# A change to a kernel

A Trainium2 kernel in Tile for eight cores. Each change is traced through the code before it is run; then its result is given, and at the end why.

## The inputs

From the reference program:

~~~python
D_MODEL = 2048
BATCH = 1
SEQ = 256
DEPTH = 1
CHUNK = 64
EPS = 1e-6
NEG_INF = -1e30
GMLP_BLOCK = 128
GMLP_GROUPS = 8
GMLP_WIDTH = 1024
GMLP_GROUP_DIM = GMLP_WIDTH // GMLP_GROUPS
ATT_HEADS = 16
ATT_HEAD_DIM = 64
ATT_WIDTH = ATT_HEADS * ATT_HEAD_DIM
LEFT_CHUNKS = 8
BAND = LEFT_CHUNKS + 1
MAX_REL = 256
N_BRANCH = 2
IN_COLS = 2 * GMLP_WIDTH + 3 * ATT_WIDTH + N_BRANCH * D_MODEL
N_GROUPS = 4
EXPERTS_PER_GROUP = 8
TOP_K = 2
D_EXPERT = 512
N_MOD = 6
kernel_name = 'hybrid_gmlp_bandattn_hmoe_adaln'
_drawn_inputs = setup_float32
def setup_float32(seed: int = 0) -> dict:
    key = jax.random.key(0)
    ks = jax.random.split(key, 24)
    f32 = jnp.float32
    L, D = DEPTH, D_MODEL
    def nrm(k, shape, scale):
        return jax.random.normal(k, shape, f32) * scale
    return {
        'x': nrm(ks[0], (BATCH, SEQ, D), 1.0),
        'c': nrm(ks[1], (BATCH, D), 1.0),
        'ada_w': nrm(ks[2], (L, D, N_MOD * D), 0.5 * D ** -0.5),
        'ada_b': nrm(ks[3], (L, N_MOD * D), 0.02),
        'norm1_g': 1.0 + nrm(ks[4], (L, D), 0.1),
        'w_in': nrm(ks[5], (L, D, IN_COLS), D ** -0.5),
        'gmlp_ln_g': 1.0 + nrm(ks[6], (L, GMLP_WIDTH), 0.1),
        'gmlp_ln_b': nrm(ks[7], (L, GMLP_WIDTH), 0.02),
        'gmlp_w_s': nrm(ks[8], (L, GMLP_GROUPS, GMLP_BLOCK, GMLP_BLOCK), GMLP_BLOCK ** -0.5),
        'gmlp_b_s': 1.0 + nrm(ks[9], (L, GMLP_GROUPS, GMLP_BLOCK), 0.1),
        'rel_bias': nrm(ks[10], (L, ATT_HEADS, 2 * MAX_REL + 1), 0.5),
        'w_branch_a': nrm(ks[11], (L, GMLP_WIDTH, D), GMLP_WIDTH ** -0.5),
        'w_branch_b': nrm(ks[12], (L, ATT_WIDTH, D), ATT_WIDTH ** -0.5),
        'w_out': nrm(ks[13], (L, D, D), D ** -0.5),
        'norm2_g': 1.0 + nrm(ks[14], (L, D), 0.1),
        'w_group': nrm(ks[15], (L, D, N_GROUPS), D ** -0.5),
        'w_expert': nrm(ks[16], (L, N_GROUPS, D, EXPERTS_PER_GROUP), D ** -0.5),
        'w1': nrm(ks[17], (L, N_GROUPS, EXPERTS_PER_GROUP, D, D_EXPERT), D ** -0.5),
        'w3': nrm(ks[18], (L, N_GROUPS, EXPERTS_PER_GROUP, D, D_EXPERT), D ** -0.5),
        'w2': nrm(ks[19], (L, N_GROUPS, EXPERTS_PER_GROUP, D_EXPERT, D), D_EXPERT ** -0.5),
        'final_g': 1.0 + nrm(ks[20], (D,), 0.1),
    }
def setup_float32(seed=0):
    import zlib
    import numpy as np
    out = dict(_drawn_inputs(seed))
    spreads = {}
    factors = {'ada_b': 2.756,
     'gmlp_ln_g': 4.019,
     'gmlp_ln_b': 30.306,
     'gmlp_b_s': 4.245,
     'rel_bias': 3.328}
    for name, (base, spread) in spreads.items():
        noise = np.random.default_rng([zlib.crc32(name.encode()), seed]).standard_normal(out[name].shape)
        drawn = base * np.exp(spread * noise) if base else spread * noise
        out[name] = jnp.asarray(drawn.astype(out[name].dtype))
    for name, factor in factors.items():
        out[name] = (out[name] * factor).astype(out[name].dtype)
    return out
def setup_inputs():
    return {k: jnp.asarray(v).astype(jnp.bfloat16) for k, v in setup_float32(0).items()}
~~~

## The kernel

This version passes the check below.

~~~python
import contextlib
import concourse.bass as bass
from concourse import mybir
from concourse.masks import make_identity
G = [list(range(8))]
F32 = mybir.dt.float32
BF = mybir.dt.bfloat16
ALU = mybir.AluOpType
AF = mybir.ActivationFunctionType
AX = mybir.AxisListType
EPS = 1e-6
DEPTH = 3
BUFS = 25
CAP = 128
WIN = 80
NEG = -1e30
def input_shard_spec():
    ax = ("core_a", "core_b", "hbm")
    pair = ("core_a", "core_b")
    return {
        "c": (None, ax),
        "ada_w": (None, ax, None),
        "norm2_g": (None, ax),
        "gmlp_ln_g": (None, pair),
        "gmlp_ln_b": (None, pair),
        "gmlp_w_s": (None, pair, None, None),
        "gmlp_b_s": (None, pair, None),
        "rel_bias": (None, pair, None),
        "w_branch_a": (None, None, ax),
        "w_branch_b": (None, None, ax),
        "w_out": (None, None, ax),
        "w_group": (None, ax, None),
        "w_expert": (None, None, ax, None),
        "w1": (None, None, ax, None, None),
        "w3": (None, None, ax, None, None),
        "w2": (None, None, ax, None, None),
        "final_g": (ax,),
    }
class Stream:
    def __init__(self, tc, pool, bufs):
        self.tc, self.nc, self.pool, self.bufs = tc, tc.nc, pool, bufs
        self.srcs, self.tiles, self.used, self.gone, self.dmas = [], [], 0, set(), []
    def load(self, dst, src):
        d = self.nc.sync.dma_start(out=dst, in_=src)
        if len(self.dmas) >= DEPTH:
            self.tc.add_manual_dep(d.ins, self.dmas[-DEPTH].ins.name, mybir.DependencyInfo(mybir.DependencyClass.Sync, mybir.DependencyReason.DATA), reason="queue depth")
        self.dmas.append(d)
    def add(self, shape, src, cut=1):
        self.srcs.append((shape, src, cut))
        return len(self.srcs) - 1
    def pump(self):
        while len(self.tiles) < len(self.srcs) and len(self.tiles) < self.used + self.bufs:
            shape, src, cut = self.srcs[len(self.tiles)]
            t = self.pool.tile(shape, BF, name=f"w{len(self.tiles)}", tag="w")
            n = shape[1] // cut
            for i in range(cut):
                sl = slice(i * n, (i + 1) * n)
                self.load(t[:, sl], src[:, sl])
            self.tiles.append(t)
    def get(self, i):
        assert i < len(self.tiles), (i, len(self.tiles))
        return self.tiles[i]
    def done(self, i):
        self.gone.add(i)
        while self.used in self.gone:
            self.used += 1
        self.pump()
def kernel(tc, ins, outs):
    nc = tc.nc
    out = outs[0]
    pid = nc.sync.partition_id()
    pv = nc.vector.partition_id()
    V, A, P_, GP = nc.vector, nc.scalar, nc.tensor, nc.gpsimd
    ET = mybir.EngineType
    with contextlib.ExitStack() as st:
        wpool = st.enter_context(tc.tile_pool(name="w", bufs=BUFS))
        sb = st.enter_context(tc.tile_pool(name="sb", bufs=1))
        ps = st.enter_context(tc.tile_pool(name="ps", bufs=8, space=bass.MemoryType.PSUM))
        st.enter_context(tc.manual_schedule(engines={ET.SP, ET.PE, ET.DVE, ET.Activation}))
        def T(shape, dt=F32, name=None, bufs=1, tag=None):
            return sb.tile(shape, dt, name=name, tag=tag or name, bufs=bufs)
        def PS(shape, dt=F32, name="p"):
            return ps.tile(shape, dt, name=name, tag="ps")
        def xchg(dst, src, name, rearrange=None):
            with tc.collective(replica_groups=G, shared_outs=[dst], sems=1, stream=name) as cc:
                (recv,) = cc.sems
                kw = {"rearrange": "R p S f -> S p R f"} if rearrange else {"repeat": "R p f -> S p R f"}
                cc.remote_dma_broadcast_einops(dst, src, remote_sem=recv, **kw)
                cc.wait_inc(recv, 16, acquire=[dst])
        ws = Stream(tc, wpool, BUFS)
        x, ada, win = ins["x"], ins["ada_w"], ins["w_in"]
        xt = T([128, 2, 2048], BF, "xt", tag="b8", bufs=3)
        for tt in range(2):
            ws.load(xt[:, tt, :], x[0, tt * 128:(tt + 1) * 128, :])
        def adat(i):
            return ws.add([128, 2, 1024], ada[0, :, i * 1024:(i + 1) * 1024].rearrange("(k p) f -> p k f", p=128))
        odd = pid % 2
        def wcol(base, step):
            c = bass.ds((pid // 2) * 256 + base + odd * step, 256)
            return [ws.add([128, 8, 256], win[0, h * 1024:(h + 1) * 1024, c].rearrange("(k p) f -> p k f", p=128)) for h in range(2)]
        adaA = [adat(i) for i in range(4)]
        wv, wq, wk = wcol(1024, 3072), wcol(0, 2048), wcol(3072, 0)
        wgt = [ws.add([128, 8, 256], win[0, h * 1024:(h + 1) * 1024, bass.ds(pid * 256 + b, 256)].rearrange("(k p) f -> p k f", p=128))
               for b in (5120, 7168) for h in range(2)]
        wa = ws.add([128, 8, 256], ins["w_branch_a"][0].rearrange("(k p) f -> p k f", p=128))
        wb = ws.add([128, 8, 256], ins["w_branch_b"][0].rearrange("(k p) f -> p k f", p=128))
        wo = [ws.add([128, 8, 256], ins["w_out"][0, h * 1024:(h + 1) * 1024, :].rearrange("(k p) f -> p k f", p=128)) for h in range(2)]
        adaB = [adat(i) for i in range(4, 10)]
        adaC = [adat(i) for i in range(10, 12)]
        ew = []
        for g in range(4):
            w1t = [ws.add([128, 4, 512], ins["w1"][0, g, 0, h * 512:(h + 1) * 512, :].rearrange("(k p) f -> p k f", p=128)) for h in range(4)]
            w3t = [ws.add([128, 4, 512], ins["w3"][0, g, 0, h * 512:(h + 1) * 512, :].rearrange("(k p) f -> p k f", p=128)) for h in range(4)]
            w2t = [ws.add([128, 2048], ins["w2"][0, g, 0, h * 128:(h + 1) * 128, :]) for h in range(4)]
            ew.append((w1t, w3t, w2t))
        ws.pump()
        rows = T([116, 128], BF, "rows")
        crow = T([2, 128], BF, "crow")
        A.dma_start(out=crow[:], in_=ins["c"][0].rearrange("(n f) -> n f", f=128))
        A.dma_start(out=rows[0:96, :], in_=ins["ada_b"][0].rearrange("(n f) -> n f", f=128))
        A.dma_start(out=rows[96:112, :], in_=ins["norm1_g"][0].rearrange("(n f) -> n f", f=128))
        A.dma_start(out=rows[112:114, :], in_=ins["norm2_g"][0].rearrange("(n f) -> n f", f=128))
        idf = T([128, 128], F32, "idf")
        make_identity(nc, idf[:])
        mhalf = T([128, 2], F32, "mhalf")
        GP.memset(mhalf[:], -0.5)
        one1 = T([128, 1], F32, "one1")
        V.memset(one1[:], 1.0)
        wsrc = T([128, 512], BF, "wsrc")
        V.memset(wsrc[:], 0.0)
        onesb = T([128, 128], BF, "onesb")
        V.memset(onesb[:], 1.0)
        onesf = T([128, 128], F32, "onesf")
        V.memset(onesf[:], 1.0)
        idb = T([128, 128], BF, "idb")
        V.tensor_copy(idb[:], idf[:])
        dum = T([128, 1], F32, "dum")
        A.activation(dum[:], one1[:], AF.Gelu)
        def rsqrt(dst, src):
            GP.tensor_tensor(out=dst, in0=src, in1=mhalf[:], op=ALU.pow)
        def warm(n):
            p = PS([128, 512], F32, "warm")
            for _ in range(n):
                P_.matmul(p[:], lhsT=wsrc[:, 0:128], rhs=wsrc[:], start=True, stop=True)
        pcT = PS([128, 2], BF, "pcT")
        P_.transpose(pcT[:], crow[:], idb[0:2, 0:2])
        th = T([128, 2], F32, "th")
        A.activation(th[:], pcT[:], AF.Tanh, scale=0.5)
        ch = T([128, 2], F32, "ch")
        V.tensor_scalar(ch[:], pcT[:], 0.5, None, op0=ALU.mult)
        cs = T([128, 2], BF, "cs")
        V.scalar_tensor_tensor(cs[:], in0=th[:], scalar=1.0, in1=ch[:], op0=ALU.add, op1=ALU.mult)
        rp = PS([128, 116], BF, "rp")
        P_.transpose(rp[:], rows[:], idb[0:116, 0:116])
        vecs = T([128, 116], F32, "vecs")
        V.tensor_copy(vecs[:, 0:114], rp[:, 0:114])
        ab8 = T([128, 96], F32, "ab8")
        V.tensor_scalar(ab8[:], vecs[:, 0:96], 0.125, None, op0=ALU.mult)
        ss = T([128, 2], F32, "ss")
        scr = T([128, 2048], BF, "scr", tag="b4", bufs=4)
        scr1 = T([128, 2048], BF, "scr1", tag="b4", bufs=4)
        scr2 = T([128, 256], BF, "scr2")
        A.activation(scr[:], xt[:, 0, :], AF.Square, accum_out=ss[:, 0:1])
        V.scalar_tensor_tensor(scr1[:], in0=xt[:, 1, :], scalar=1.0, in1=xt[:, 1, :], op0=ALU.mult, op1=ALU.mult, accum_out=ss[:, 1:2])
        rin = T([128, 2], F32, "rin")
        V.tensor_scalar(rin[:], ss[:], 1.0 / 2048, EPS, op0=ALU.mult, op1=ALU.add)
        rstd1 = T([128, 2], F32, "rstd1")
        rsqrt(rstd1[:], rin[:])
        xn = T([128, 2, 2048], BF, "xn", tag="b8", bufs=3)
        for tt in range(2):
            V.tensor_scalar(xn[:, tt, :], xt[:, tt, :], rstd1[:, tt:tt + 1], None, op0=ALU.mult)
        xo = T([128, 2, 256], BF, "xo")
        V.tensor_copy(xo[:], xt[:, :, bass.ds(pv * 256, 256)])
        psA = PS([128, 32], F32, "psA")
        def mvA(i):
            w = ws.get(adaA[i])
            for j in range(8):
                m = i * 8 + j
                for k in range(2):
                    P_.matmul(psA[:, m:m + 1], lhsT=w[:, k, j * 128:(j + 1) * 128], rhs=cs[:, k:k + 1], start=k == 0, stop=k == 1)
            ws.done(adaA[i])
        hT0 = T([128, 16, 256], BF, "hT0", tag="b8", bufs=3)
        def xposes(q):
            tp = PS([128, 4, 256], BF, "tp")
            for j in range(4):
                for tt in range(2):
                    k = q * 4 + j
                    P_.transpose(tp[:, j, tt * 128:(tt + 1) * 128], xn[:, tt, k * 128:(k + 1) * 128], idb[:])
            if q % 2:
                A.copy(hT0[:, q * 4:q * 4 + 4, :], tp[:])
            else:
                V.tensor_copy(hT0[:, q * 4:q * 4 + 4, :], tp[:])
        mvA(0)
        mvA(1)
        mvA(2)
        xposes(0)
        xposes(1)
        mvA(3)
        mAs = T([128, 32], F32, "mAs")
        V.tensor_tensor(out=mAs[:], in0=psA[:], in1=ab8[:, 0:32], op=ALU.add)
        xposes(2)
        xposes(3)
        mAr = T([128, 8, 32], F32, "mAr")
        xchg(mAr[:], mAs[:], "modA")
        wsp = T([128, 2, 128], BF, "wsp")
        GP.dma_start(out=wsp[:], in_=ins["gmlp_w_s"][0].rearrange("g t s -> t g s"))
        lng = T([128, 256], BF, "lng")
        GP.dma_start(out=lng[:], in_=ins["gmlp_ln_g"][0].partition_broadcast(128))
        lnb = T([128, 256], BF, "lnb")
        GP.dma_start(out=lnb[:], in_=ins["gmlp_ln_b"][0].partition_broadcast(128))
        H = T([128, 4, 256], BF, "H", tag="s1")
        rb = ins["rel_bias"][0, 0:4, :]
        GP.dma_start(out=H[:], in_=bass.AP(rb.tensor, rb.offset + 129, [[1, 128], [513, 4], [1, 256]]))
        bsb = T([128, 2, 128], BF, "bsb")
        GP.dma_start(out=bsb[:], in_=ins["gmlp_b_s"][0].partition_broadcast(128))
        alt = T([128, 2, 8], F32, "alt")
        GP.memset(alt[:], 0.0)
        GP.memset(alt[:, 0, 0:8:2], 1.0)
        GP.memset(alt[:, 1, 1:8:2], 1.0)
        J = T([128, 128], BF, "J")
        GP.memset(J[:], 0.0)
        GP.affine_select(out=J[:], in_=J[:], compare_op=ALU.not_equal, fill=1.0, base=-127, pattern=[[1, 128]], channel_multiplier=1)
        U = T([128, 128], BF, "U")
        GP.memset(U[:], 1.0)
        GP.affine_select(out=U[:], in_=U[:], compare_op=ALU.is_gt, fill=0.0, base=0, pattern=[[1, 128]], channel_multiplier=-1)
        iot = T([128, 128], BF, "iot")
        GP.iota(iot[:], pattern=[[1, 128]], base=1, channel_multiplier=0, allow_small_or_imprecise_dtypes=True)
        aT = [T([128, 4, 128], BF, f"aT{g}") for g in range(4)]
        for t in aT:
            GP.memset(t[:], 0.0)
        warm(8)
        mA = T([128, 32], F32, "mA")
        V.tensor_reduce(out=mA[:], in_=mAr[:].rearrange("p r f -> p f r"), axis=AX.X, op=ALU.add)
        A1 = T([128, 16], F32, "A1")
        V.scalar_tensor_tensor(A1[:], in0=mA[:, 16:32], scalar=1.0, in1=vecs[:, 96:112], op0=ALU.add, op1=ALU.mult)
        hT = T([128, 16, 256], BF, "hT", tag="b8", bufs=3)
        for k in range(16):
            if k % 4 == 3:
                A.activation(hT[:, k, :], hT0[:, k, :], AF.Identity, bias=mA[:, k:k + 1], scale=A1[:, k:k + 1])
            else:
                V.tensor_scalar(hT[:, k, :], hT0[:, k, :], A1[:, k:k + 1], mA[:, k:k + 1], op0=ALU.mult, op1=ALU.add)
        role = T([128, 2, 1], F32, "role")
        V.tensor_copy(role[:], alt[:, :, bass.ds(pv, 1)])
        isg, isa = role[:, 0], role[:, 1]
        def tokmajor(w, tt):
            p = PS([128, 256], F32, "ptm")
            for k in range(16):
                P_.matmul(p[:], lhsT=hT[:, k, tt * 128:(tt + 1) * 128], rhs=ws.get(w[k // 8])[:, k % 8, :], start=k == 0, stop=k == 15)
            return p
        def chmajor(w, hf):
            p = PS([128, 256], F32, "pcm")
            for k in range(16):
                P_.matmul(p[:], lhsT=ws.get(w[k // 8])[:, k % 8, hf * 128:(hf + 1) * 128], rhs=hT[:, k, :], start=k == 0, stop=k == 15)
            return p
        def gone(w):
            for i in w:
                ws.done(i)
        vg = T([128, 2, 256], F32, "vg", tag="s2")
        vb = T([128, 2, 256], BF, "vb")
        lst = T([128, 2, 2], F32, "lst")
        for tt in range(2):
            p = tokmajor(wv, tt)
            A.activation(vg[:, tt, :], p[:], AF.Gelu, accum_out=lst[:, tt, 0:1])
            V.tensor_copy(vb[:, tt, :], p[:])
            V.scalar_tensor_tensor(scr2[:], in0=vg[:, tt, :], scalar=1.0, in1=vg[:, tt, :], op0=ALU.mult, op1=ALU.mult, accum_out=lst[:, tt, 1:2])
        gone(wv)
        V.tensor_scalar(lst[:], lst[:], isg, None, op0=ALU.mult)
        lsr = T([128, 8, 4], F32, "lsr")
        xchg(lsr[:], lst[:].rearrange("p a b -> p (a b)"), "ln")
        V.memset(H[0:64, :, 0:64], NEG)
        qT = T([128, 2, 256], BF, "qT")
        kT = T([128, 2, 256], BF, "kT")
        ug = T([128, 2, 256], F32, "ug", tag="s3")
        for hf in range(2):
            p = chmajor(wq, hf)
            A.activation(ug[:, hf, :], p[:], AF.Gelu)
            V.tensor_scalar(qT[:, hf, :], p[:], 0.125, None, op0=ALU.mult)
        gone(wq)
        A.activation(dum[:], one1[:], AF.Exp)
        nmx = T([128, 4, 2], F32, "nmx")
        sme = T([128, 4, 2], F32, "sme")
        pex = T([128, 4, 384], BF, "pex")
        prb = T([128, 4, 384], BF, "prb")
        pT = T([128, 4, 3, 128], BF, "pT")
        tg = T([128, 4, 256], F32, "tg", tag="b4", bufs=4)
        QS = ((0, slice(0, 128)), (1, slice(128, 384)))
        def scores(h):
            hs = slice(h % 2 * 64, h % 2 * 64 + 64)
            sc = PS([128, 384], F32, "sc")
            for i, (q, kk, off) in enumerate(((0, 0, 0), (1, 0, 1), (1, 1, 0))):
                reg = sc[:, i * 128:(i + 1) * 128]
                P_.matmul(reg, lhsT=H[:, h, off * 128:(off + 1) * 128], rhs=J[:], start=True, stop=False)
                P_.matmul(reg, lhsT=qT[hs, h // 2, q * 128:(q + 1) * 128], rhs=kT[hs, h // 2, kk * 128:(kk + 1) * 128], start=False, stop=True)
            for qt, sl in QS:
                V.tensor_reduce(out=nmx[:, h, qt:qt + 1], in_=sc[:, sl], axis=AX.X, op=ALU.max, negate=True)
            for qt, sl in QS:
                A.activation(pex[:, h, sl], sc[:, sl], AF.Exp, bias=nmx[:, h, qt:qt + 1], accum_out=sme[:, h, qt:qt + 1])
        def probs(h):
            V.reciprocal(sme[:, h, :], sme[:, h, :])
            for qt, sl in QS:
                V.tensor_scalar(prb[:, h, sl], pex[:, h, sl], sme[:, h, qt:qt + 1], None, op0=ALU.mult)
        def turn(h):
            tpp = PS([128, 3, 128], BF, "tpp")
            for i in range(3):
                P_.transpose(tpp[:, i, :], prb[:, h, i * 128:(i + 1) * 128], idb[:])
            A.copy(pT[:, h], tpp[:])
        def gate(gi, dt):
            p = PS([128, 256], F32, "pg")
            for k in range(16):
                P_.matmul(p[:], lhsT=ws.get(wgt[gi * 2 + k // 8])[:, k % 8, dt * 128:(dt + 1) * 128], rhs=hT[:, k, :], start=k == 0, stop=k == 15)
            return p
        def values(hf):
            p = PS([128, 256], F32, "py")
            for h in (2 * hf, 2 * hf + 1):
                hs = slice(h % 2 * 64, h % 2 * 64 + 64)
                vs = slice(h * 64, h * 64 + 64)
                P_.matmul(p[hs, 0:128], lhsT=vb[:, 0, vs], rhs=pT[:, h, 0, :], start=True, stop=True)
                P_.matmul(p[hs, 128:256], lhsT=vb[:, 0, vs], rhs=pT[:, h, 1, :], start=True, stop=False)
                P_.matmul(p[hs, 128:256], lhsT=vb[:, 1, vs], rhs=pT[:, h, 2, :], start=False, stop=True)
            return p
        p = chmajor(wk, 0)
        V.tensor_copy(kT[:, 0, :], p[:])
        pk1 = chmajor(wk, 1)
        gone(wk)
        scores(0)
        scores(1)
        ls = T([128, 2, 2], F32, "ls")
        V.tensor_reduce(out=ls[:].rearrange("p a b -> p (a b)"), in_=lsr[:].rearrange("p r f -> p f r"), axis=AX.X, op=ALU.add)
        V.tensor_scalar(ls[:], ls[:], 1.0 / 1024, None, op0=ALU.mult)
        mu2 = T([128, 2], F32, "mu2")
        V.tensor_tensor(out=mu2[:], in0=ls[:, :, 0], in1=ls[:, :, 0], op=ALU.mult)
        var = T([128, 2], F32, "var")
        V.scalar_tensor_tensor(var[:], in0=ls[:, :, 1], scalar=EPS, in1=mu2[:], op0=ALU.add, op1=ALU.subtract)
        V.tensor_scalar(var[:], var[:], EPS, None, op0=ALU.max)
        rstdl = T([128, 2], F32, "rstdl")
        rsqrt(rstdl[:], var[:])
        V.tensor_copy(kT[:, 1, :], pk1[:])
        probs(0)
        pga = [gate(0, 0)]
        scores(2)
        scores(3)
        probs(1)
        turn(0)
        turn(1)
        vn = T([128, 2, 256], BF, "vn")
        V.tensor_scalar(vg[:, 1, :], vg[:, 1, :], ls[:, 1, 0:1], rstdl[:, 1:2], op0=ALU.subtract, op1=ALU.mult)
        GP.tensor_tensor(out=vg[:, 1, :], in0=vg[:, 1, :], in1=lng[:], op=ALU.mult)
        GP.tensor_tensor(out=vn[:, 1, :], in0=vg[:, 1, :], in1=lnb[:], op=ALU.add)
        V.scalar_tensor_tensor(vg[:, 0, :], in0=vg[:, 0, :], scalar=ls[:, 0, 0:1], in1=lng[:], op0=ALU.subtract, op1=ALU.mult)
        V.scalar_tensor_tensor(vn[:, 0, :], in0=vg[:, 0, :], scalar=rstdl[:, 0:1], in1=lnb[:], op0=ALU.mult, op1=ALU.add)
        WT = T([128, 2, 128], BF, "WT")
        wtp = PS([128, 2, 128], BF, "wtp")
        for g in range(2):
            P_.transpose(wtp[:, g, :], wsp[:, g, :], idb[:])
        V.tensor_copy(WT[:], wtp[:])
        V.memset(WT[64:128, :, 0:64], 0.0)
        pga.append(gate(0, 1))
        ws.done(wgt[0])
        ws.done(wgt[1])
        probs(2)
        probs(3)
        turn(2)
        turn(3)
        yt = T([128, 2, 256], F32, "yt", tag="s4")
        yy = T([128, 2, 256], BF, "yy")
        for g in range(2):
            pm = PS([128, 2, 128], F32, "pm")
            for nb in range(2):
                P_.matmul(pm[:, nb, :], lhsT=vn[:, nb, g * 128:(g + 1) * 128], rhs=WT[:, g, :], start=True, stop=True)
            V.tensor_tensor(out=yt[:, g, :].rearrange("p (a b) -> p a b", a=2), in0=pm[:], in1=bsb[:, g:g + 1, :].to_broadcast([128, 2, 128]), op=ALU.add)
        yr = []
        for g in range(2):
            V.scalar_tensor_tensor(yt[:, g, :], in0=yt[:, g, :], scalar=isg, in1=ug[:, g, :], op0=ALU.mult, op1=ALU.mult)
            py = values(g)
            V.scalar_tensor_tensor(yy[:, g, :], in0=py[:], scalar=isa, in1=yt[:, g, :], op0=ALU.mult, op1=ALU.add)
            yr.append(T([128, 8, 256], BF, f"yr{g}", tag="b4", bufs=4))
            xchg(yr[g][:], yy[:, g, :], f"yy{g}")
        for dt in range(2):
            A.activation(tg[:, dt, :], pga[dt][:], AF.Tanh, scale=0.5)
        Wr = T([128, 2, 36], BF, "Wr")
        GP.dma_start(out=Wr[:, :, 0:4], in_=ins["w_group"][0].rearrange("(k p) f -> p k f", p=128))
        for g in range(4):
            GP.dma_start(out=Wr[:, :, 4 + 8 * g:12 + 8 * g], in_=ins["w_expert"][0, g].rearrange("(k p) f -> p k f", p=128))
        fgb = T([128, 256], BF, "fgb")
        GP.dma_start(out=fgb[:], in_=ins["final_g"][:].partition_broadcast(128))
        for dt in range(2):
            p = gate(1, dt)
            A.activation(tg[:, 2 + dt, :], p[:], AF.Tanh, scale=0.5)
        ws.done(wgt[2])
        ws.done(wgt[3])
        warm(10)
        def branch(w, which, dt):
            p = PS([128, 256], F32, "pb")
            for i in range(8):
                hf, j = i // 4, i % 4
                k = j * 2 + hf
                P_.matmul(p[:], lhsT=w[:, k, dt * 128:(dt + 1) * 128], rhs=yr[hf][:, j * 2 + which, :], start=i == 0, stop=i == 7)
            return p
        t1 = T([128, 2, 256], F32, "t1")
        t2 = T([128, 2, 256], F32, "t2")
        pre = T([128, 512], BF, "pre")
        for dt in range(2):
            p = branch(ws.get(wb), 1, dt)
            V.scalar_tensor_tensor(t1[:, dt, :], in0=tg[:, 2 + dt, :], scalar=1.0, in1=p[:], op0=ALU.add, op1=ALU.mult)
        ws.done(wb)
        for dt in range(2):
            p = branch(ws.get(wa), 0, dt)
            V.scalar_tensor_tensor(t2[:, dt, :], in0=tg[:, dt, :], scalar=1.0, in1=p[:], op0=ALU.add, op1=ALU.mult)
            V.tensor_tensor(out=pre[:, dt * 256:(dt + 1) * 256], in0=t1[:, dt, :], in1=t2[:, dt, :], op=ALU.add)
        ws.done(wa)
        prer = T([128, 8, 512], BF, "prer", tag="b8", bufs=3)
        xchg(prer[:], pre[:], "pre")
        xoT = T([128, 2, 256], F32, "xoT")
        pxo = PS([128, 2, 256], BF, "pxo")
        for dt in range(2):
            for tt in range(2):
                P_.transpose(pxo[:, dt, tt * 128:(tt + 1) * 128], xo[:, tt, dt * 128:(dt + 1) * 128], idb[:])
        V.tensor_copy(xoT[:], pxo[:])
        def modB(tiles, m0, np_, name):
            pb_ = PS([128, 8, np_ * 2], F32, "ps" + name)
            for i, ti in enumerate(tiles):
                w = ws.get(ti)
                for j in range(8):
                    m = i * 8 + j
                    part, s, dt = m // 16, (m % 16) // 2, m % 2
                    for k in range(2):
                        P_.matmul(pb_[:, s, part * 2 + dt:part * 2 + dt + 1], lhsT=w[:, k, j * 128:(j + 1) * 128], rhs=cs[:, k:k + 1], start=k == 0, stop=k == 1)
                ws.done(ti)
            snd = T([128, 8, np_ * 2], F32, name + "s")
            V.tensor_tensor(out=snd[:].rearrange("p s (a t) -> p s a t", t=2), in0=pb_[:].rearrange("p s (a t) -> p s a t", t=2),
                            in1=ab8[:, m0:m0 + 16 * np_].rearrange("p (a s t) -> p s a t", s=8, t=2), op=ALU.add)
            rcv = T([128, 8, np_ * 2], F32, name + "r")
            xchg(rcv[:], snd[:], name, True)
            return rcv
        def modB2(rcv, np_, name):
            m = T([128, np_ * 2], F32, name)
            V.tensor_reduce(out=m[:], in_=rcv[:].rearrange("p r f -> p f r"), axis=AX.X, op=ALU.add)
            return m
        def wout(dt):
            p = PS([128, 256], F32, "po")
            for k in range(16):
                P_.matmul(p[:], lhsT=ws.get(wo[k // 8])[:, k % 8, dt * 128:(dt + 1) * 128],
                          rhs=prer[:, k // 2, (k % 2) * 256:(k % 2) * 256 + 256], start=k == 0, stop=k == 15)
            return p
        rB = modB(adaB, 32, 3, "mB")
        po = [wout(dt) for dt in range(2)]
        ws.done(wo[0])
        ws.done(wo[1])
        mB = modB2(rB, 3, "mB")
        g1h = T([128, 2], F32, "g1h")
        V.tensor_scalar(g1h[:], mB[:, 0:2], 0.5, None, op0=ALU.mult)
        A2 = T([128, 2], F32, "A2")
        V.scalar_tensor_tensor(A2[:], in0=mB[:, 4:6], scalar=1.0, in1=vecs[:, 112:114], op0=ALU.add, op1=ALU.mult)
        WrA = T([128, 2, 36], BF, "WrA")
        B2b = T([128, 2, 128], BF, "B2b")
        for dt in range(2):
            V.tensor_scalar(WrA[:, dt, :], Wr[:, dt, :], A2[:, dt:dt + 1], None, op0=ALU.mult)
            V.tensor_scalar(B2b[:, dt, :], onesf[:], mB[:, 2 + dt:3 + dt], None, op0=ALU.mult)
        lgs = T([128, 110], F32, "lgs")
        x2T = T([128, 2, 256], F32, "x2T", tag="s4")
        x2b = T([128, 2, 256], BF, "x2b")
        sq = T([128, 2, 256], BF, "sq")
        for dt in range(2):
            V.scalar_tensor_tensor(x2T[:, dt, :], in0=po[dt][:], scalar=g1h[:, dt:dt + 1], in1=xoT[:, dt, :], op0=ALU.mult, op1=ALU.add)
            A.copy(x2b[:, dt, :], x2T[:, dt, :])
            V.tensor_tensor(out=sq[:, dt, :], in0=x2T[:, dt, :], in1=x2T[:, dt, :], op=ALU.mult)
        pc = PS([128, 36], F32, "pc")
        for dt in range(2):
            P_.matmul(pc[:], lhsT=B2b[:, dt, :], rhs=Wr[:, dt, :], start=dt == 0, stop=dt == 1)
        A.copy(lgs[:, 74:110], pc[:])
        pl = PS([128, 2, 37], F32, "pl")
        for tt in range(2):
            for dt in range(2):
                P_.matmul(pl[:, tt, 0:36], lhsT=x2b[:, dt, tt * 128:(tt + 1) * 128], rhs=WrA[:, dt, :], start=dt == 0, stop=dt == 1)
            for dt in range(2):
                P_.matmul(pl[:, tt, 36:37], lhsT=sq[:, dt, tt * 128:(tt + 1) * 128], rhs=onesb[:, 0:1], start=dt == 0, stop=dt == 1)
        V.tensor_copy(lgs[:, 0:74], pl[:].rearrange("p a b -> p (a b)"))
        lgr = T([128, 8, 110], F32, "lgr")
        xchg(lgr[:], lgs[:], "lg")
        px2 = PS([128, 2, 256], F32, "px2")
        for tt in range(2):
            for dt in range(2):
                P_.transpose(px2[:, tt, dt * 128:(dt + 1) * 128], x2T[:, dt, tt * 128:(tt + 1) * 128], idf[:])
        x2 = T([128, 2, 256], F32, "x2")
        A.copy(x2[:], px2[:])
        A.activation(dum[:], one1[:], AF.Exp)
        rC = modB(adaC, 80, 1, "mC")
        warm(8)
        lg = T([128, 110], F32, "lg")
        V.tensor_reduce(out=lg[:], in_=lgr[:].rearrange("p r f -> p f r"), axis=AX.X, op=ALU.add)
        lgv = lg[:, 0:74].rearrange("p (t f) -> p t f", t=2)
        rin2 = T([128, 2], F32, "rin2")
        V.tensor_scalar(rin2[:], lgv[:, :, 36], 1.0 / 2048, EPS, op0=ALU.mult, op1=ALU.add)
        rstd2 = T([128, 2], F32, "rstd2")
        rsqrt(rstd2[:], rin2[:])
        L = T([128, 2, 36], F32, "L")
        xs = T([128, 2, 256], BF, "xs")
        for tt in range(2):
            V.scalar_tensor_tensor(L[:, tt, :], in0=lgv[:, tt, 0:36], scalar=rstd2[:, tt:tt + 1], in1=lg[:, 74:110], op0=ALU.mult, op1=ALU.add)
            A.activation(xs[:, tt, :], x2[:, tt, :], AF.Copy, scale=rstd2[:, tt:tt + 1])
        gmx = T([128, 2, 1], F32, "gmx")
        V.tensor_reduce(out=gmx[:], in_=L[:, :, 0:4], axis=AX.X, op=ALU.max)
        pen = T([128, 2, 4], F32, "pen")
        V.tensor_tensor(out=pen[:], in0=L[:, :, 0:4], in1=gmx[:].to_broadcast([128, 2, 4]), op=ALU.is_ge)
        V.tensor_scalar(pen[:], pen[:], 1.0, 1e30, op0=ALU.subtract, op1=ALU.mult)
        em = T([128, 2, 4, 8], F32, "em")
        V.tensor_tensor(out=em[:], in0=L[:, :, 4:36].rearrange("p t (g e) -> p t g e", g=4), in1=pen[:].unsqueeze(3).to_broadcast([128, 2, 4, 8]), op=ALU.add)
        top = T([128, 2, 8], F32, "top")
        emf = em[:].rearrange("p t g e -> p t (g e)")
        for tt in range(2):
            V.max(out=top[:, tt, :], in_=emf[:, tt, :])
        sel = T([128, 2, 32], BF, "sel")
        V.tensor_tensor(out=sel[:], in0=emf, in1=top[:, :, 1:2].to_broadcast([128, 2, 32]), op=ALU.is_ge)
        sel4 = sel[:].rearrange("p t (g e) -> p t g e", g=4)
        pp = PS([128, 2, 4, 8], F32, "pp")
        for tt in range(2):
            mms = [(pp[:, tt], U, sel4[:, tt])]
            if tt:
                mms.append((pp[:, tt], onesb, sel4[:, 0]))
            for tj in range(2):
                for g in range(3):
                    mms.append((pp[:, tt, g + 1:4, :], onesb, sel4[:, tj, g:g + 1, :].to_broadcast([128, 3 - g, 8])))
            for i, (o, l, r) in enumerate(mms):
                P_.matmul(o, lhsT=l[:], rhs=r, start=i == 0, stop=i == len(mms) - 1)
        pn = PS([128, 32], F32, "pn")
        for tt in range(2):
            P_.matmul(pn[:], lhsT=onesb[:], rhs=sel[:, tt, :], start=tt == 0, stop=tt == 1)
        pos4 = T([128, 2, 4, 8], F32, "pos4")
        V.scalar_tensor_tensor(pos4[:], in0=pp[:], scalar=1.0, in1=sel4, op0=ALU.add, op1=ALU.mult)
        posm = T([128, 16], F32, "posm")
        V.tensor_reduce(out=posm[:].rearrange("p (t e) -> p t e", t=2), in_=pos4[:].rearrange("p t g e -> p t e g"), axis=AX.X, op=ALU.max)
        Pm = T([128, 2, 8, 128], BF, "Pm", tag="b4", bufs=4)
        for hf in range(2):
            for tt in range(2):
                for r in range(hf * 4, hf * 4 + 4):
                    V.tensor_scalar(Pm[:, tt, r, :], iot[:], posm[:, tt * 8 + r:tt * 8 + r + 1], None, op0=ALU.is_equal)
        xd = T([128, 8, 2, 128], BF, "xd", tag="b4", bufs=4)
        for hf in range(2):
            for dt in range(2):
                p = PS([128, 4, 128], F32, "pd")
                for tt in range(2):
                    P_.matmul(p[:].rearrange("p a b -> p (a b)"), lhsT=xs[:, tt, dt * 128:(dt + 1) * 128],
                              rhs=Pm[:, tt, hf * 4:hf * 4 + 4, :].rearrange("p a b -> p (a b)"), start=tt == 0, stop=tt == 1)
                if dt:
                    A.activation(xd[:, hf * 4:hf * 4 + 4, dt, :], p[:], AF.Identity, bias=mB[:, 2 + dt:3 + dt], scale=A2[:, dt:dt + 1])
                else:
                    V.tensor_scalar(xd[:, hf * 4:hf * 4 + 4, dt, :], p[:], A2[:, dt:dt + 1], mB[:, 2 + dt:3 + dt], op0=ALU.mult, op1=ALU.add)
        XT = T([128, 8, 256], BF, "XT", tag="b4", bufs=4)
        xchg(XT[:], xd[:].rearrange("p s a b -> p s (a b)"), "xd", True)
        cnt = T([128, 4, 8], F32, "cnt")
        V.tensor_copy(cnt[:], pn[:].rearrange("p (g e) -> p g e", g=4))
        tot = T([128, 10], F32, "tot")
        V.tensor_reduce(out=tot[:, 0:8], in_=cnt[:].rearrange("p g e -> p e g"), axis=AX.X, op=ALU.add)
        V.tensor_reduce(out=tot[:, 8:9], in_=tot[:, 0:8], axis=AX.X, op=ALU.max)
        V.tensor_reduce(out=tot[:, 9:10], in_=cnt[:].rearrange("p g e -> p (g e)"), axis=AX.X, op=ALU.max)
        most = T([128, 1], F32, "most")
        V.scalar_tensor_tensor(most[:], in0=tot[:, 8:9], scalar=float(WIN - CAP), in1=tot[:, 9:10], op0=ALU.add, op1=ALU.max)
        offs = T([128, 4], F32, "offs")
        own = T([128, 4], F32, "own")
        V.tensor_copy(own[:].unsqueeze(2), cnt[:, :, bass.ds(pv, 1)])
        V.memset(offs[:, 0:1], 0.0)
        for g in range(3):
            V.tensor_tensor(out=offs[:, g + 1:g + 2], in0=offs[:, g:g + 1], in1=own[:, g:g + 1], op=ALU.add)
        V.tensor_scalar(offs[:], offs[:], float(CAP - WIN), None, op0=ALU.min)
        keep = T([128, 1], F32, "keep")
        V.memset(keep[:], 1.0)
        nums = T([128, 5], mybir.dt.int32, "nums")
        V.tensor_copy(nums[:, 0:4], offs[:])
        V.tensor_copy(nums[:, 4:5], most[:])
        mC = modB2(rC, 1, "mC")
        def gate2(name):
            dg = T([128, 2, 128], F32, "dg" + name, tag="dg")
            g = T([128, 256], F32, "g2b" + name, tag="g2b")
            p = PS([128, 256], F32, "pg2")
            for dt in range(2):
                V.tensor_scalar(dg[:, dt, :], idf[:], mC[:, dt:dt + 1], None, op0=ALU.mult)
                P_.matmul(p[:, dt * 128:(dt + 1) * 128], lhsT=onesf[:], rhs=dg[:, dt, :], start=True, stop=True)
            V.tensor_copy(g[:], p[:])
            return g
        def combine(name):
            E = T([128, 2, 36], F32, "E" + name)
            V.tensor_tensor(out=E[:, :, 0:32], in0=emf, in1=top[:, :, 0:1].to_broadcast([128, 2, 32]), op=ALU.subtract)
            V.tensor_tensor(out=E[:, :, 32:36], in0=L[:, :, 0:4], in1=gmx[:].to_broadcast([128, 2, 4]), op=ALU.subtract)
            A.activation(E[:], E[:], AF.Exp)
            den = T([128, 2, 2], F32, "den" + name)
            V.tensor_reduce(out=den[:, :, 1:2], in_=E[:, :, 32:36], axis=AX.X, op=ALU.add)
            V.tensor_tensor(out=E[:, :, 0:32], in0=E[:, :, 0:32], in1=sel[:], op=ALU.mult)
            V.tensor_reduce(out=den[:, :, 0:1], in_=E[:, :, 0:32], axis=AX.X, op=ALU.add)
            wgt_ = T([128, 2, 1], F32, "wgt_" + name)
            V.tensor_tensor(out=wgt_[:], in0=den[:, :, 0:1], in1=den[:, :, 1:2], op=ALU.mult)
            V.reciprocal(wgt_[:], wgt_[:])
            cmb = T([128, 2, 32], F32, "cmb" + name)
            V.tensor_tensor(out=cmb[:], in0=E[:, :, 0:32], in1=wgt_[:].to_broadcast([128, 2, 32]), op=ALU.mult)
            cmf = T([128, 2, 4, 1], F32, "cmf" + name)
            V.tensor_copy(cmf[:], cmb[:].rearrange("p t (g e) -> p t g e", g=4)[:, :, :, bass.ds(pv, 1)])
            return cmf
        def spill():
            room = [T([128, 2, 2048], BF, f"room{i}", tag="b8", bufs=3) for i in range(3)]
            def W(i, n):
                return room[i // 2][:, i % 2, :].rearrange("p (a b) -> p a b", a=n)
            wi = 0
            g2 = gate2("s")
            cmo = T([128, 2, 4], BF, "cmo")
            V.tensor_copy(cmo[:], combine("s")[:, :, :, 0])
            io2 = T([128, 128], F32, "io2")
            Po2 = T([128, 2, 1, 128], BF, "Po2")
            cw2 = T([128, 4], F32, "cw2")
            z2 = t2[:, 0, :]
            for half in range(2):
                GP.iota(io2[:], pattern=[[1, 128]], base=half * CAP + 1, channel_multiplier=0, allow_small_or_imprecise_dtypes=True)
                Pm2 = W(0, 16).rearrange("p (t r) f -> p t r f", t=2)
                for tt in range(2):
                    for r in range(8):
                        V.tensor_scalar(Pm2[:, tt, r, :], io2[:], posm[:, tt * 8 + r:tt * 8 + r + 1], None, op0=ALU.is_equal)
                xd2 = W(1, 16).rearrange("p (r t) f -> p r t f", r=8)
                for hf in range(2):
                    for dt in range(2):
                        p = PS([128, 4, 128], F32, "pd2")
                        for tt in range(2):
                            P_.matmul(p[:].rearrange("p a b -> p (a b)"), lhsT=xs[:, tt, dt * 128:(dt + 1) * 128],
                                      rhs=Pm2[:, tt, hf * 4:hf * 4 + 4, :].rearrange("p a b -> p (a b)"), start=tt == 0, stop=tt == 1)
                        V.tensor_scalar(xd2[:, hf * 4:hf * 4 + 4, dt, :], p[:], A2[:, dt:dt + 1], mB[:, 2 + dt:3 + dt], op0=ALU.mult, op1=ALU.add)
                XT2 = W(2, 8)
                xchg(XT2, xd2.rearrange("p s a b -> p s (a b)"), f"xd2{half}", True)
                V.tensor_copy(Po2[:], Pm2[:, :, bass.ds(pv, 1), :])
                pcw2 = PS([128, 4], F32, "pcw2")
                for tt in range(2):
                    P_.matmul(pcw2[:], lhsT=Po2[:, tt, 0, :], rhs=cmo[:, tt, :], start=tt == 0, stop=tt == 1)
                V.tensor_copy(cw2[:], pcw2[:])
                PT2 = W(3, 16).rearrange("p (r t) f -> p r t f", r=8)
                for q in range(2):
                    tp2 = PS([128, 4, 2, 128], BF, "tp3")
                    for r in range(4):
                        for tt in range(2):
                            P_.transpose(tp2[:, r, tt, :], Pm2[:, tt, q * 4 + r, :], idb[:])
                    V.tensor_copy(PT2[:, q * 4:q * 4 + 4], tp2[:])
                Y2 = [PS([128, 512], F32, f"Z{n}") for n in range(4)]
                for g in range(4):
                    pu2 = []
                    for w in ("w1", "w3"):
                        p = PS([128, 512], F32, "up2")
                        for h in range(4):
                            t = W(4 + wi % 2, 4)
                            wi += 1
                            GP.dma_start(out=t, in_=ins[w][0, g, 0, h * 512:(h + 1) * 512, :].rearrange("(k p) f -> p k f", p=128))
                            for j in range(4):
                                k = h * 4 + j
                                P_.matmul(p[:], lhsT=XT2[:, k // 2, (k % 2) * 128:(k % 2) * 128 + 128], rhs=t[:, j, :], start=k == 0, stop=k == 15)
                        pu2.append(p)
                    sa2 = t1[:].rearrange("p a b -> p (a b)")
                    A.activation(sa2, pu2[0][:], AF.Silu)
                    act2 = pex[:].rearrange("p a b -> p (a b)")[:, 0:512]
                    V.scalar_tensor_tensor(act2, in0=pu2[1][:], scalar=cw2[:, g:g + 1], in1=sa2, op0=ALU.mult, op1=ALU.mult)
                    tpa = PS([128, 4, 128], BF, "tpa2")
                    for j in range(4):
                        P_.transpose(tpa[:, j, :], act2[:, j * 128:(j + 1) * 128], idb[:])
                    aT2 = prb[:].rearrange("p a b -> p (a b)")[:, 0:512].rearrange("p (k f) -> p k f", k=4)
                    V.tensor_copy(aT2, tpa[:])
                    for k in range(4):
                        t = W(4 + wi % 2, 1)[:, 0, :]
                        wi += 1
                        GP.dma_start(out=t, in_=ins["w2"][0, g, 0, k * 128:(k + 1) * 128, :])
                        for n in range(4):
                            P_.matmul(Y2[n][:], lhsT=aT2[:, k, :], rhs=t[:, n * 512:(n + 1) * 512], start=g == 0 and k == 0, stop=g == 3 and k == 3)
                ysd2 = W(1, 8)
                for n in range(4):
                    V.tensor_copy(ysd2[:, 2 * n:2 * n + 2, :].rearrange("p a b -> p (a b)"), Y2[n][:])
                yrv2 = W(2, 8)
                xchg(yrv2, ysd2, f"y2{half}", True)
                for tt in range(2):
                    pz2 = PS([128, 256], F32, "pz2")
                    for r in range(8):
                        P_.matmul(pz2[:], lhsT=PT2[:, r, tt, :], rhs=yrv2[:, r, :], start=r == 0, stop=r == 7)
                    V.tensor_tensor(out=z2, in0=pz2[:], in1=g2[:], op=ALU.mult)
                    V.tensor_tensor(out=x2[:, tt, :], in0=x2[:, tt, :], in1=z2, op=ALU.add)
            V.memset(keep[:], 0.0)
        full = nc.values_load(nums[0:1, 4:5], min_val=0, max_val=256)
        with tc.If(full > WIN):
            spill()
        first = [nc.values_load(nums[0:1, g:g + 1], engines=(ET.PE, ET.DVE), min_val=0, max_val=CAP - WIN) for g in range(4)]
        warm(4)
        cmf = combine("")
        A.activation(dum[:], one1[:], AF.Silu)
        V.tensor_scalar(cmf[:], cmf[:], keep[:], None, op0=ALU.mult)
        Po = T([128, 2, 1, 128], BF, "Po")
        V.tensor_copy(Po[:], Pm[:, :, bass.ds(pv, 1), :])
        PoC = T([128, 2, 4, 128], BF, "PoC", tag="s1")
        for tt in range(2):
            for g in range(4):
                V.tensor_scalar(PoC[:, tt, g, :], Po[:, tt, 0, :], cmf[:, tt, g, :], None, op0=ALU.mult)
        def slotweights():
            pcw = PS([128, 4, 128], F32, "pcw")
            for tt in range(2):
                P_.matmul(pcw[:], lhsT=onesb[:], rhs=PoC[:, tt], start=tt == 0, stop=tt == 1)
            cwB = T([128, 4, 128], F32, "cwB", tag="s2")
            V.tensor_copy(cwB[:], pcw[:])
            return cwB
        Y = [PS([128, 512], F32, f"Y{n}") for n in range(4)]
        for g in range(4):
            w1t, w3t, w2t = ew[g]
            win = bass.ds(first[g], WIN)
            def up(wt, name):
                p = PS([128, 4, WIN], F32, name)
                for k in range(16):
                    for f in range(4):
                        P_.matmul(p[:, f, :], lhsT=ws.get(wt[k // 4])[:, k % 4, f * 128:(f + 1) * 128],
                                  rhs=XT[:, k // 2, bass.ds(first[g] + (k % 2) * 128, WIN)], start=k == 0 and f == 0, stop=k == 15 and f == 3)
                    if k % 4 == 3:
                        ws.done(wt[k // 4])
                return p
            pa1 = up(w1t, "pa1")
            sa = T([128, 4, WIN], F32, "sa", bufs=2)
            A.activation(sa[:], pa1[:], AF.Silu)
            if g == 0:
                cwB = slotweights()
                PT = T([128, 8, 2, 128], BF, "PT", tag="b4", bufs=4)
                for q in range(2):
                    tp2 = PS([128, 4, 2, 128], BF, "tp2")
                    for r in range(4):
                        for tt in range(2):
                            P_.transpose(tp2[:, r, tt, :], Pm[:, tt, q * 4 + r, :], idb[:])
                    V.tensor_copy(PT[:, q * 4:q * 4 + 4], tp2[:])
                g2b = gate2("")
            V.tensor_tensor(out=sa[:], in0=sa[:], in1=cwB[:, g:g + 1, win].to_broadcast([128, 4, WIN]), op=ALU.mult)
            pb1 = up(w3t, "pb1")
            V.tensor_tensor(out=aT[g][:, :, win], in0=pb1[:], in1=sa[:], op=ALU.mult)
            for k in range(4):
                w = ws.get(w2t[k])
                for n in range(4):
                    P_.matmul(Y[n][:], lhsT=aT[g][:, k, :], rhs=w[:, n * 512:(n + 1) * 512], start=g == 0 and k == 0, stop=g == 3 and k == 3)
                ws.done(w2t[k])
        ysd = T([128, 8, 256], BF, "ysd", tag="b4", bufs=4)
        for n in range(4):
            (V.tensor_copy if n % 2 else A.copy)(ysd[:, 2 * n:2 * n + 2, :].rearrange("p a b -> p (a b)"), Y[n][:])
        warm(8)
        yrv = T([128, 8, 256], BF, "yrv", tag="b4", bufs=4)
        xchg(yrv[:], ysd[:], "y", True)
        x3 = T([128, 2, 256], F32, "x3", tag="s3")
        ot = T([128, 2, 8, 256], BF, "ot", tag="b8", bufs=3)
        FR = []
        for tt in range(2):
            pz = PS([128, 256], F32, "pz")
            for r in range(8):
                P_.matmul(pz[:], lhsT=PT[:, r, tt, :], rhs=yrv[:, r, :], start=r == 0, stop=r == 7)
            fin = T([128, 129], F32, f"fin{tt}")
            V.tensor_tensor(out=x3[:, tt, :], in0=pz[:], in1=g2b[:], op=ALU.mult)
            V.tensor_tensor(out=x3[:, tt, :], in0=x3[:, tt, :], in1=x2[:, tt, :], op=ALU.add)
            A.activation(scr2[:], x3[:, tt, :], AF.Square, accum_out=fin[:, 128:129])
            V.tensor_tensor(out=fin[:, 0:128].bitcast(BF), in0=x3[:, tt, :], in1=fgb[:], op=ALU.mult)
            finr = T([128, 8, 129], F32, f"finr{tt}", tag="b8", bufs=3)
            xchg(finr[:], fin[:], f"fin{tt}")
            FR.append(finr)
        for tt in range(2):
            finr = FR[tt]
            sf = T([128, 2], F32, f"sf{tt}")
            V.tensor_reduce(out=sf[:, 0:1], in_=finr[:, :, 128:129].rearrange("p r f -> p f r"), axis=AX.X, op=ALU.add)
            V.tensor_scalar(sf[:, 0:1], sf[:, 0:1], 1.0 / 2048, EPS, op0=ALU.mult, op1=ALU.add)
            GP.tensor_tensor(out=sf[:, 1:2], in0=sf[:, 0:1], in1=mhalf[:, 0:1], op=ALU.pow)
            V.tensor_scalar(ot[:, tt], finr[:, :, 0:128].bitcast(BF), sf[:, 1:2], None, op0=ALU.mult)
            nc.sync.dma_start(out=out[0, tt * 128:(tt + 1) * 128, :], in_=ot[:, tt].rearrange("p r f -> p (r f)"))
~~~

## The check

Each version is built for the chip and then run in the instruction-level simulator with its race detector on. The run must end, and the outputs must be finite and agree with the reference within bounds. A version can fail by a data race, a semaphore race, a deadlock, NaN or inf, wrong values, a read of memory that it has not written, or a refusal by the build. The simulator fills memory that was never written with NaN and refuses most reads of bytes that still belong to an earlier tile. Tile gives a tile its slot at its first write; tiles of one tag take their slots in the order in which the code first writes them, while other ready work may be reordered; a deadlock over slots is found when the kernel is built.

## Change 1, to the kernel above

~~~diff
--- before.py
+++ after.py
@@ -130,6 +130,10 @@
         V.memset(wsrc[:], 0.0)
         onesb = T([128, 128], BF, "onesb")
         V.memset(onesb[:], 1.0)
+        eights = T([128, 128], BF, "eights")
+        V.memset(eights[:], 640.0 / WIN)
+        fives = T([128, 128], BF, "fives")
+        V.memset(fives[:], 640.0 / CAP)
         onesf = T([128, 128], F32, "onesf")
         V.memset(onesf[:], 1.0)
         idb = T([128, 128], BF, "idb")
@@ -485,7 +489,7 @@
         A.copy(x2[:], px2[:])
         A.activation(dum[:], one1[:], AF.Exp)
         rC = modB(adaC, 80, 1, "mC")
-        warm(8)
+        warm(24)
         lg = T([128, 110], F32, "lg")
         V.tensor_reduce(out=lg[:], in_=lgr[:].rearrange("p r f -> p f r"), axis=AX.X, op=ALU.add)
         lgv = lg[:, 0:74].rearrange("p (t f) -> p t f", t=2)
@@ -522,15 +526,20 @@
                     mms.append((pp[:, tt, g + 1:4, :], onesb, sel4[:, tj, g:g + 1, :].to_broadcast([128, 3 - g, 8])))
             for i, (o, l, r) in enumerate(mms):
                 P_.matmul(o, lhsT=l[:], rhs=r, start=i == 0, stop=i == len(mms) - 1)
-        pn = PS([128, 32], F32, "pn")
-        for tt in range(2):
-            P_.matmul(pn[:], lhsT=onesb[:], rhs=sel[:, tt, :], start=tt == 0, stop=tt == 1)
+        pn = PS([128, 40], F32, "pn")
+        for i, (o, l, r) in enumerate([(pn[:, 0:32], eights, sel[:, tt, :]) for tt in range(2)]
+                                      + [(pn[:, 32:40], fives, sel4[:, tt, g]) for tt in range(2) for g in range(4)]):
+            P_.matmul(o, lhsT=l[:], rhs=r, start=i == 0, stop=i == 9)
+        warm(4)
         pos4 = T([128, 2, 4, 8], F32, "pos4")
         V.scalar_tensor_tensor(pos4[:], in0=pp[:], scalar=1.0, in1=sel4, op0=ALU.add, op1=ALU.mult)
         posm = T([128, 16], F32, "posm")
         V.tensor_reduce(out=posm[:].rearrange("p (t e) -> p t e", t=2), in_=pos4[:].rearrange("p t g e -> p t e g"), axis=AX.X, op=ALU.max)
         Pm = T([128, 2, 8, 128], BF, "Pm", tag="b4", bufs=4)
+        most = T([128, 1], mybir.dt.int32, "most")
         for hf in range(2):
+            if hf:
+                V.tensor_reduce(out=most[:], in_=pn[:], axis=AX.X, op=ALU.max)
             for tt in range(2):
                 for r in range(hf * 4, hf * 4 + 4):
                     V.tensor_scalar(Pm[:, tt, r, :], iot[:], posm[:, tt * 8 + r:tt * 8 + r + 1], None, op0=ALU.is_equal)
@@ -547,26 +556,6 @@
                     V.tensor_scalar(xd[:, hf * 4:hf * 4 + 4, dt, :], p[:], A2[:, dt:dt + 1], mB[:, 2 + dt:3 + dt], op0=ALU.mult, op1=ALU.add)
         XT = T([128, 8, 256], BF, "XT", tag="b4", bufs=4)
         xchg(XT[:], xd[:].rearrange("p s a b -> p s (a b)"), "xd", True)
-        cnt = T([128, 4, 8], F32, "cnt")
-        V.tensor_copy(cnt[:], pn[:].rearrange("p (g e) -> p g e", g=4))
-        tot = T([128, 10], F32, "tot")
-        V.tensor_reduce(out=tot[:, 0:8], in_=cnt[:].rearrange("p g e -> p e g"), axis=AX.X, op=ALU.add)
-        V.tensor_reduce(out=tot[:, 8:9], in_=tot[:, 0:8], axis=AX.X, op=ALU.max)
-        V.tensor_reduce(out=tot[:, 9:10], in_=cnt[:].rearrange("p g e -> p (g e)"), axis=AX.X, op=ALU.max)
-        most = T([128, 1], F32, "most")
-        V.scalar_tensor_tensor(most[:], in0=tot[:, 8:9], scalar=float(WIN - CAP), in1=tot[:, 9:10], op0=ALU.add, op1=ALU.max)
-        offs = T([128, 4], F32, "offs")
-        own = T([128, 4], F32, "own")
-        V.tensor_copy(own[:].unsqueeze(2), cnt[:, :, bass.ds(pv, 1)])
-        V.memset(offs[:, 0:1], 0.0)
-        for g in range(3):
-            V.tensor_tensor(out=offs[:, g + 1:g + 2], in0=offs[:, g:g + 1], in1=own[:, g:g + 1], op=ALU.add)
-        V.tensor_scalar(offs[:], offs[:], float(CAP - WIN), None, op0=ALU.min)
-        keep = T([128, 1], F32, "keep")
-        V.memset(keep[:], 1.0)
-        nums = T([128, 5], mybir.dt.int32, "nums")
-        V.tensor_copy(nums[:, 0:4], offs[:])
-        V.tensor_copy(nums[:, 4:5], most[:])
         mC = modB2(rC, 1, "mC")
         def gate2(name):
             dg = T([128, 2, 128], F32, "dg" + name, tag="dg")
@@ -674,11 +663,19 @@
                     V.tensor_tensor(out=z2, in0=pz2[:], in1=g2[:], op=ALU.mult)
                     V.tensor_tensor(out=x2[:, tt, :], in0=x2[:, tt, :], in1=z2, op=ALU.add)
             V.memset(keep[:], 0.0)
-        full = nc.values_load(nums[0:1, 4:5], min_val=0, max_val=256)
-        with tc.If(full > WIN):
+        keep = T([128, 1], F32, "keep")
+        V.memset(keep[:], 1.0)
+        full = nc.values_load(most[0:1, 0:1], min_val=0, max_val=2048)
+        with tc.If(full > 640):
             spill()
-        first = [nc.values_load(nums[0:1, g:g + 1], engines=(ET.PE, ET.DVE), min_val=0, max_val=CAP - WIN) for g in range(4)]
-        warm(4)
+        own = T([128, 4], F32, "own")
+        V.tensor_scalar(own[:].unsqueeze(2), pn[:, 0:32].rearrange("p (g e) -> p g e", g=4)[:, :, bass.ds(pv, 1)], WIN / 640.0, None, op0=ALU.mult)
+        offs = T([128, 3], F32, "offs")
+        V.tensor_copy(offs[:, 0:1], own[:, 0:1])
+        for g in range(2):
+            V.tensor_tensor(out=offs[:, g + 1:g + 2], in0=offs[:, g:g + 1], in1=own[:, g + 1:g + 2], op=ALU.add)
+        nums = T([128, 3], mybir.dt.int32, "nums")
+        V.tensor_scalar(nums[:], offs[:], float(CAP - WIN), None, op0=ALU.min)
         cmf = combine("")
         A.activation(dum[:], one1[:], AF.Silu)
         V.tensor_scalar(cmf[:], cmf[:], keep[:], None, op0=ALU.mult)
@@ -698,13 +695,14 @@
         Y = [PS([128, 512], F32, f"Y{n}") for n in range(4)]
         for g in range(4):
             w1t, w3t, w2t = ew[g]
-            win = bass.ds(first[g], WIN)
+            first = nc.values_load(nums[0:1, g - 1:g], engines=(ET.PE, ET.DVE), min_val=0, max_val=CAP - WIN) if g else 0
+            win = bass.ds(first, WIN)
             def up(wt, name):
                 p = PS([128, 4, WIN], F32, name)
                 for k in range(16):
                     for f in range(4):
                         P_.matmul(p[:, f, :], lhsT=ws.get(wt[k // 4])[:, k % 4, f * 128:(f + 1) * 128],
-                                  rhs=XT[:, k // 2, bass.ds(first[g] + (k % 2) * 128, WIN)], start=k == 0 and f == 0, stop=k == 15 and f == 3)
+                                  rhs=XT[:, k // 2, bass.ds(first + (k % 2) * 128, WIN)], start=k == 0 and f == 0, stop=k == 15 and f == 3)
                     if k % 4 == 3:
                         ws.done(wt[k // 4])
                 return p
~~~

### Trace

**1. The hunks.**
- Hunk 1: `eights` and `fives`, [128,128] bf16 SBUF tiles filled by DVE.
- Hunk 2: `warm(8)` becomes `warm(24)`, one PSUM tile of tag "ps".
- Hunk 3: `pn` widens to 40 fp32 columns with ten matmuls. `warm(4)` follows. `most` becomes int32, reduced from `pn` inside the `Pm` loop.
- Hunk 4: `cnt`, `tot`, `own`, `offs`, `keep`, `nums` and the old `most` leave.
- Hunk 5: `keep` is made before the `If`. The test becomes `full > 640`. `own`, `offs[128,3]` and `nums[128,3]` come after the `If`, and the old `warm(4)` leaves.
- Hunk 6: `first` is loaded per group, and is the integer 0 for g = 0.

**2. The new constants.** `640.0 / WIN` is 8.0 and `640.0 / CAP` is 5.0, both exact in bf16. DVE writes both tiles whole, far ahead of their first use as `lhsT`.

SBUF per partition, roughly: "w" 25 x 4096 = 102400, "b8" 24576, "b4" 16384. The other named tiles come to about 66400, so the total is near 209700 against about 208 KiB. The margin is near 3 KiB. Growth: +512 for the two tiles, -128 for `cnt`, -64 for `tot` padded; the rest cancels within 32-byte padding. About +320 bytes fits.

**3. Does the ten-matmul group in `pn` sum correctly?** The list is two entries on `pn[:, 0:32]`, then eight on `pn[:, 32:40]`, so i runs 0 to 9 and `stop=i == 9` falls on the last.
- i = 0, start: the bank's bits clear, columns 0-31 are written and their bits set.
- i = 1: adds, giving 8 x count.
- i = 2, no start, columns 32-39: the Trainium skill's PSUM page says a matmul without the first flag overwrites where the bit is clear. It overwrites.
- i = 3 to 9: add, giving 5 x (the count of expert index e over four groups).

All 40 columns are written in one 2 KiB bank. Shapes: `sel[:, tt, :]` is [128,32] and `sel4[:, tt, g]` is [128,8], matching their outputs. No stale bit can enter.

**4. Is `full > 640` the old test?** The old one was max(total - 48, count) > 80, meaning total > 128 or count > 80. The new one is 5 x total > 640 or 8 x count > 640: the same integers. A count is at most 256, giving 2048. A token picks two distinct experts in one group, so a total is at most 256, giving 1280. `max_val=2048` holds.

**5. Is `most` legal?** `V.tensor_reduce(out=most[:], in_=pn[:], axis=AX.X, op=ALU.max)` has one PSUM input, free axis, and a 4-byte SBUF output. Values are whole numbers under 2^24, so fp32 to int32 is exact. A maximum accumulates nothing, so a low-precision accumulation check has no sum to object to. The int32 output of a reduce is new in this kernel, however, and the Trainium skill does not say how the builder treats it; some doubt stays.

The read comes after the ten PE writes by a tracked dependency. Sixteen `Pm` writes are split eight before and eight after it, none touching `pn`.

**6. `pn` now lives across the `If`. Can its bank starve `spill()`?** Its last read is `V.tensor_scalar(own[:].unsqueeze(2), pn[:, 0:32]...)`, after the block. If slots were a strict ring, the eighth tile after `pn` would need its slot: `warm`, four `pd`, `pg2`, `pd2`, then another `pd2` inside the block, a cycle.

The allocation is not a ring. In the original loop Y0-Y3 stay live while `pa1`, `pb1` of g = 1, 2, 3 take six more slots out of eight. A ring would return to Y0 at g = 3 before its last write, and that version builds. Slots therefore come from whatever is free.

Count inside `spill()` for g >= 1: Y2 4, `pn` 1, two `up2`, making 7; `tpa2` makes 8 at most, and both `up2` are read before `tpa2` is first written. At g = 0 Y2 is not yet written. At the end: Y2 up to 4, `pn`, `pz2`. Before Y2: `pd2`, `pcw2`, `tp3` are each drained by an earlier DVE copy. Eight banks suffice.

**7. Names and order around the `If`.** `spill` writes `keep`, bound and memset to 1.0 before `spill()` is called. It reads none of `nums`, `offs`, `own` or `cnt`. `V.memset(keep[:], 0.0)` in the block precedes the later multiply of `cmf` on DVE. `full` reads `most[0:1, 0:1]`, written earlier.

**8. The offsets.** `own` multiplies by `WIN / 640.0` = 0.125, restoring counts exactly. The source is fp32 PSUM, with a DVE register offset pv in 0..7 over eight columns: element-aligned, in bounds, one PSUM input. Shapes are [128,4,1] on both sides.

- `offs[0]` = own0.
- g = 0: `offs[1]` = own0 + own1.
- g = 1: `offs[2]` = that + own2.

All three columns are written before `nums[:] = min(offs, 48)`. Old first[1..3] were these sums clamped and first[0] was 0. Group g reads `nums[0:1, g - 1:g]`: columns 0, 1, 2 for g = 1, 2, 3. The same numbers arrive.

**9. The loop with `first`.** At g = 0, `bass.ds(0, 80)` and `bass.ds(128, 80)` are constant starts inside XT's 256 columns. At g = 3, at most 48 + 128 + 80 = 256: the edge exactly. `aT[g][:, :, win]` reaches at most 128. `up` reads `first` within its own iteration. The loads for PE and DVE wait on `nums`, whose DVE writes precede the loop and wait on nothing in it, so no cycle forms.

**10. The warm-ups.** 24 matmuls overwrite one private tile with start set each time; nobody reads it. The new `warm(4)` sits between `pn` and the `pd` tiles; live banks there are `pp`, `pn`, `warm`, and `pp` drains through `pos4`. The removed `warm(4)` carried no data or wait.

**11. Weighing.** No ordering, range or value fault is met. The riskiest new access is the late read of `pn` after the `If`; the Y0-Y3 lifetimes beside six `pa1`/`pb1` tiles show free-slot allocation, and the count of 8 closes it. The remaining doubt is the int32 reduce output and the register-offset PSUM read, each a possible builder refusal with no line against it. The forecast is that the version passes.

Verdict before the run: it passes the check (chance of passing: 84 in 100).

### Result

The version deadlocked.

~~~text
concourse.bass_interp.DeadlockException: Deadlock detected!
Tile pg2_1253 (needed by I-1247, BassTileConditionalBlock from kernel.py::669) is waiting for a slot of tag 'ps' of pool 'ps' (bufs=8); only 1 of that tag's slots is held (by pn_1167), but this control-flow block can't start until as many are free as its body uses.
If the tiles on a line above must be live at the same time, raise bufs= for their tag or give some of them another tag.
Core 0, ins I-2037, InstTensorScalarPtr from kernel.py::672 deadlocked waiting for instruction I-1247, BassTileConditionalBlock from kernel.py::669 to start in instruction I-2037
Core 0, ins I-2039, InstTensorCopy from kernel.py::674 deadlocked waiting for instruction I-2037, InstTensorScalarPtr from kernel.py::672 to complete in instruction I-2039
Core 0, ins I-2040, InstTensorTensor from kernel.py::676 deadlocked waiting for instruction I-2039, InstTensorCopy from kernel.py::674 to complete in instruction I-2040
Core 0, ins I-2040, InstTensorTensor from kernel.py::676 deadlocked waiting for instruction I-2037, InstTensorScalarPtr from kernel.py::672 to complete in instruction I-2040
Core 0, ins I-2041, InstTensorTensor from kernel.py::676 deadlocked waiting for instruction I-2040, InstTensorTensor from kernel.py::676 to complete in instruction I-2041
Core 0, ins I-2041, InstTensorTensor from kernel.py::676 deadlocked waiting for instruction I-2037, InstTensorScalarPtr from kernel.py::672 to complete in instruction I-2041
Core 0, ins I-2043, InstTensorScalarPtr from kernel.py::678 deadlocked waiting for instruction I-2040, InstTensorTensor from kernel.py::676 to complete in instruction I-2043
Core 0, ins I-2043, InstTensorScalarPtr from kernel.py::678 deadlocked waiting for instruction I-2039, InstTensorCopy from kernel.py::674 to complete in instruction I-2043
[cut]
~~~

## Trying a fix

The message says `pg2_1253`, needed by conditional block I-1247, waits for a slot of tag 'ps' while one of the eight, `pn_1167`, is held. A block starts only when as many slots are free as its body uses. Seven are free after `pn`, so this body, which first writes more than eight tiles of the tag in turn, needs all eight. Change 1 moved the last read of `pn`, the `V.tensor_scalar` into `own`, below `with tc.If(full > 640):`. That read is I-2037, which waits for the block, and the block waits for the release that follows it. I-2039 to I-2043 only follow in the chain; the rest is cut. This repair ends the life of `pn` before the `If`. Reading `own` there suffices; `offs` and `nums` read only SBUF and can stay below.

~~~diff
--- before.py
+++ after.py
@@ -666,9 +666,9 @@
         keep = T([128, 1], F32, "keep")
         V.memset(keep[:], 1.0)
+        own = T([128, 4], F32, "own")
+        V.tensor_scalar(own[:].unsqueeze(2), pn[:, 0:32].rearrange("p (g e) -> p g e", g=4)[:, :, bass.ds(pv, 1)], WIN / 640.0, None, op0=ALU.mult)
         full = nc.values_load(most[0:1, 0:1], min_val=0, max_val=2048)
         with tc.If(full > 640):
             spill()
-        own = T([128, 4], F32, "own")
-        V.tensor_scalar(own[:].unsqueeze(2), pn[:, 0:32].rearrange("p (g e) -> p g e", g=4)[:, :, bass.ds(pv, 1)], WIN / 640.0, None, op0=ALU.mult)
         offs = T([128, 3], F32, "offs")
         V.tensor_copy(offs[:, 0:1], own[:, 0:1])
~~~

Both reads of `pn`, into `most` and into `own`, now come before the `If`, so all eight slots can come free, as in the passing kernel. The message names no other holder. `own` keeps its size, so the SBUF total does not change, and `spill()` does not write it. What remains is a second fault the deadlock hid: the int32 output of the reduce, or the per-group loads of `first`. Neither has a rule against it, so a pass is likely. Chance of passing: 88 in 100.

The patched version passed the check.

The run confirms that reading `pn` before the `If` removes the deadlock and that no second fault was hidden behind it; the patched version was not run on a chip. It does not show how the body's need is counted: that more than eight tiles make it eight is an inference. The patch cures the fault and puts one more DVE operation before the block. Right after the reduce into `most` would serve too.

## Why change 1 failed

The deciding rule is printed in the message: the block "can't start until as many are free as its body uses". A free-slot count taken tile by tile inside `spill()` therefore does not apply. In the passing kernel `V.tensor_copy(cnt[:], pn[:]...)` took the counts out before the `If`, so no "ps" tile was held across it.

On a chip. The build stops while the instructions are being ordered, so no program exists and nothing reaches a chip.

The trace in hindsight. Step 6 went wrong. It asked the right question, "Can its bank starve `spill()`?", and closed it with "Eight banks suffice". It assumed that the body takes slots one by one as its tiles are written, so that a live peak of 7 beside `pn` would do. A `tc.If` body is scheduled as one discrete unit, and its slots must be free before it starts.

The evidence from `Y0`-`Y3` shows free-slot allocation in straight-line code and says nothing about a block. The code printed the warning: `spill()` writes more "ps" tiles than `bufs=8`, and the change removed the copy that had emptied `pn` before the block.

Step 11 repeats the error by naming this read as closed by that count. Step 7 checked names around the `If` but not slots held across it. Step 9's "so no cycle forms" looks at the loop alone: the `nums` write that it relies on was itself stuck behind the `own` read. Step 2's total was rounded although its margin was small; the patched version keeps the same tiles and passed, so space was not the fault.

To carry over. When a change moves a tile's last read past a `tc.If`, check whether that tile's tag is also used inside the body: the block starts only when as many of the tag's slots are free as its body uses, so a live-peak count that includes the held tile is not enough.
